# A change to a kernel

A Trainium2 kernel in raw Bass. Each change is traced through the code before it is run; then its result is given, and at the end why.

## The inputs

From the reference program:

~~~python
D_MODEL = 1024
BATCH = 1
SEQ = 256
DEPTH = 1
SSD_HEADS = 16
SSD_HEAD_DIM = 64
SSD_INNER = SSD_HEADS * SSD_HEAD_DIM
SSD_GROUPS = 2
SSD_STATE = 128
SSD_CONV = 4
SSD_CHUNK = 128
CONV_CH = SSD_INNER + 2 * SSD_GROUPS * SSD_STATE
SB_HEADS = 8
SB_HEAD_DIM = 64
SB_INNER = SB_HEADS * SB_HEAD_DIM
SB_BLOCK = 128
N_BRANCH = 2
MEM_LEN = 256
XA_HEADS = 4
XA_HEAD_DIM = 128
XA_INNER = XA_HEADS * XA_HEAD_DIM
N_EXPERTS = 32
TOP_K = 4
D_FF = D_MODEL
SWIGLU_LIMIT = 7.0
SWIGLU_ALPHA = 1.702
MOE_BLOCK = 256
EPS = 1e-6
SPLIT_Z = SSD_INNER
SPLIT_XBC = SPLIT_Z + CONV_CH
SPLIT_DT = SPLIT_XBC + SSD_HEADS
SPLIT_Q = SPLIT_DT + SB_INNER
SPLIT_K = SPLIT_Q + SB_INNER
SPLIT_V = SPLIT_K + SB_INNER
N_IN = SPLIT_V + N_BRANCH * D_MODEL
kernel_name = "hybrid_ssd_stickbreak_moe_block"
~~~

The reference program's inputs, by name, type and shape:

~~~text
x: float32 [1, 256, 1024]
mem: float32 [1, 256, 1024]
g_mix: float32 [1, 1024]
w_in: float32 [1, 1024, 6160]
conv_w: float32 [1, 4, 1536]
conv_b: float32 [1, 1536]
dt_bias: float32 [1, 16]
a_log: float32 [1, 16]
d_skip: float32 [1, 16]
g_ssd: float32 [1, 1024]
w_ssd_out: float32 [1, 1024, 1024]
w_sb_out: float32 [1, 512, 1024]
w_out: float32 [1, 1024, 1024]
g_xattn: float32 [1, 1024]
g_mem: float32 [1, 1024]
w_xq: float32 [1, 1024, 512]
w_xkv: float32 [1, 1024, 1024]
w_xo: float32 [1, 512, 1024]
g_moe: float32 [1, 1024]
w_router: float32 [1, 1024, 32]
b_router: float32 [1, 32]
w_gu: float32 [1, 32, 1024, 2048]
b_gu: float32 [1, 32, 2048]
w_down: float32 [1, 32, 1024, 1024]
b_down: float32 [1, 32, 1024]
g_final: float32 [1024]
~~~

## The kernel

This version passes the check below. Parts that the changes do not touch are left out, as marked.

~~~python
from contextlib import ExitStack
import numpy as np
import concourse.bass as bass
from concourse import mybir
F32 = mybir.dt.float32
F32R = mybir.dt.float32r
BF16 = mybir.dt.bfloat16
U32 = mybir.dt.uint32
I32 = mybir.dt.int32
ALU = mybir.AluOpType
ACT = mybir.ActivationFunctionType
AX = mybir.AxisListType
P = 128
D = 1024
T = 256
TB = T // P
KD = D // P
EPS = 1e-6
H_SSD, PD, NST, GRP = 16, 64, 128, 2
# ... lines 20 to 23 left out
H_XA, DX = 4, 128
NE, TOPK, FF = 32, 4, 1024
# ... lines 26 to 32 left out
RING = 12
CH = 2048
SW = 512
# ... lines 36 to 42 left out
PAIRS = 10
OLD_PAIRS = 8
GU_PR = KD // 2
EXP_PR = GU_PR + FF // P // 4
# ... lines 47 to 63 left out
for _n, _s in enumerate(STRIPES):
    FIRST.setdefault(_s[0], _n)
CHUNKS = [(n, c) for n, st in enumerate(STRIPES) for c in range(st[3] // 4)]
CHUNKS.remove((FIRST["xv"], 1))
CHUNKS.insert(CHUNKS.index((FIRST["xq"], 1)) + 1, (FIRST["xv"], 1))
CHUNK_AT = {c: i for i, c in enumerate(CHUNKS)}
FRONT_CH = len(CHUNKS)
EMPTIED = sorted(range(len(STRIPES)), key=lambda n: CHUNK_AT[(n, STRIPES[n][3] // 4 - 1)])
def emptied(n):
    if STRIPES[n][0] == "xbc":
        return "conv", 4 * (n + 1)
    before = EMPTIED[:EMPTIED.index(n) + 1]
    return STRIPES[n][5], sum(STRIPES[i][5] == STRIPES[n][5] and STRIPES[i][0] != "xbc" for i in before)
def products_done(n):
    return CHUNK_AT[(n, STRIPES[n][3] // 4 - 1)] + 1
SPLIT = 3
KT = 4
RING_SPLIT = RING - 2 * SPLIT - 1
LO_DVE = 2
LAST_RAW = FRONT_CH - RING_SPLIT
X_SLOT, HALF_SLOT = RING_SPLIT, RING_SPLIT + 1
def slot(m):
    return m % RING_SPLIT
def filled(m):
    return 16 * sum(slot(i) == slot(m) for i in range(m + 1))
LO_HALF = KT // 2
def lo_tile(m, k):
    if m == 0:
        return ("dve", k + 1) if k < LO_HALF else ("pool", k - LO_HALF + 1)
    if m < LO_DVE:
        return "dve", KT * m - LO_HALF + k + 1
    return "pool", LO_HALF + KT * (m - LO_DVE) + k + 1
def lo_counts(m):
    return dict(lo_tile(m, k) for k in range(KT))
def lo_count(m):
    return lo_tile(m, KT - 1)
def hi_count(m, k):
# ... lines 101 to 129 stand in the diff
XLO = {TR_MERGED: (2, 4)}
K_BANK = (5, 7, 4, 6)
SQUARED = {"x": 1, "y": 5, "mem": 7, "h1": 8, "h2": 10, "final0": 11, "final1": 12}
ROW_MIX, ROW_XATTN, ROW_MEM, ROW_SSD = 0, KD, 2 * KD, 3 * KD
ROW_CW = 4 * KD
ROW_CB = ROW_CW + CONV * NCB
ROWS = ROW_CB + NCB
def build(nc, x, mem, g_mix, w_in, conv_w, conv_b, dt_bias, a_log, d_skip, g_ssd, w_ssd_out,
          w_sb_out, w_out, g_xattn, g_mem, w_xq, w_xkv, w_xo, g_moe, w_router, b_router,
          w_gu, b_gu, w_down, b_down, g_final, out):
    mats = {"w_in": w_in[0], "w_xkv": w_xkv[0], "w_ssd_out": w_ssd_out[0], "w_sb_out": w_sb_out[0],
            "w_out": w_out[0], "w_xq": w_xq[0], "w_xo": w_xo[0]}
    ctx = ExitStack()
    with ctx:
        def sb(name, shape, dt=F32):
            return ctx.enter_context(nc.sbuf_tensor(name, shape, dt))
        def sem(name):
            return ctx.enter_context(nc.semaphore(name))
        def aligned():
            return -(-nc.sbuf_base // 32) * 32
        aligned_of = {}
        ring_at = aligned()
        ring = sb("ring", [P, RING, CH])
        h_at = aligned()
        h = sb("h", [P, TB, D])
        nT_at = aligned()
        nT = sb("nT", [P, KD, T])
        once = nc.alloc_sbuf_tensor_at("once", [P, 2, CH], F32, offset=h_at)
        xT_hi = nc.alloc_sbuf_tensor_at("xT_hi", [P, KD, T], F32R, offset=ring_at + RING_SPLIT * CH * 4)
        xT_lo = nc.alloc_sbuf_tensor_at("xT_lo", [P, KD, T], F32R, offset=nT_at)
# ... lines 160 to 170 stand in the diff
        kv = sb("kv", [P, CH])
        small = sb("small", [P, CH])
# ... lines 173 to 185 stand in the diff
        u_strict = sb("u_strict", [P, P])
        front_tri = sb("front_tri", [P, 4, P])
        nones, u_incl, l_strict, nl_incl = (front_tri[:, i, :] for i in range(4))
        identx = sb("identx", [P, TABW])
        iota_s = sb("iota_s", [P, SLOTS])
        iota_e = sb("iota_e", [P, NE])
        wr = sb("wr", [P, KD, NE])
        gmoe = sb("gmoe", [P, KD])
        head_rows = sb("head_rows", [P, 3, H_SSD])
        brt = sb("brt", [P, NE])
        ss = sb("ss", [P, 16])
        mhalf = sb("mhalf", [P, 4])
        lg = sb("lg", [P, TB, NE])
        top8 = sb("top8", [P, TB, 8])
        idx8 = sb("idx8", [P, TB, 8], U32)
        idxf = sb("idxf", [P, TB, TOPK])
        g4 = sb("g4", [P, TB, TOPK])
        rsm = sb("rsm", [P, 8])
        xas = sb("xas", [P, 3, 2 * H_XA])
        mask = sb("mask", [P, TB, NE])
        gate_d = sb("gate_d", [P, TB, NE])
        gateT = sb("gateT", [2 * NE, TB, P])
        cnt_f = sb("cnt_f", [P, 1])
        cnt_i = sb("cnt_i", [P, 1], I32)
        w_dt = nc.alloc_sbuf_tensor_at("w_dt", [P, KD, H_SSD], F32, offset=aligned_of["xs"])
        w_dt_hi, w_dt_lo = (nc.alloc_sbuf_tensor_at(f"w_dt_{part}", [P, KD, H_SSD], F32R,
                                                    offset=aligned_of["junk"] + i * KD * H_SSD * 4)
                            for i, part in enumerate(("hi", "lo")))
        mem_lo = nc.alloc_sbuf_tensor_at("mem_lo", [P, KD, T], F32R, offset=aligned_of["xs"])
        mem_hi = nc.alloc_sbuf_tensor_at("mem_hi", [P, KD, T], F32R, offset=kv_at)
        sb_hi = nc.alloc_sbuf_tensor_at("sb_hi", [P, SB_IN // P, T], F32R, offset=aligned_of["qT"])
        sb_lo = nc.alloc_sbuf_tensor_at("sb_lo", [P, SB_IN // P, T], F32R, offset=aligned_of["scr"])
        o_hi, o_lo = (nc.alloc_sbuf_tensor_at(f"o_{name}", [P, H_XA, T], F32R,
                                              offset=aligned_of["scr"] + i * H_XA * T * 4)
                      for i, name in enumerate(("hi", "lo")))
        kT = kv[:, 0:D].rearrange("p (c t) -> p c t", t=T)
        v = kv[:, D:].rearrange("p (b d) -> p b d", b=TB)
# ... lines 223 to 228 left out
        z = xbuf[:, 0:TB * D].rearrange("p (b d) -> p b d", b=TB)
        xw = xbuf[:, TB * D:TB * D + D]
        merged = z
        xdt = xn
        memx = xn
        xkT = xn[:, 0, :].rearrange("p (c t) -> p c t", t=T)
        xv = xn[:, 1, :].rearrange("p (b d) -> p b d", b=TB)
        dfac = scr[:, 0:2, :]
        efac = scr[:, 2:4, :]
        s0 = scr[:, 0:2, :]
        dtT = scr[0:H_SSD, 2, 0:T]
        gfac = scr2
        SBC = 3 * P
        xcf = xcT[:].rearrange("p c t -> p (c t)")
        sp = [xcf[:, 768 * i:768 * (i + 1)].rearrange("p (a b) -> p a b", a=2) for i in range(2)]
        wsb = [xcf[:, 768 * (2 + i):768 * (3 + i)].rearrange("p (a b) -> p a b", a=2) for i in range(2)]
        xqT = kT
        hn2 = xn
        prob = xbuf[:, 0:TB * D].rearrange("p (u m) -> p u m", m=T)
        probT = small[:].rearrange("p (h m t) -> p h m t", h=H_XA, m=TB)
        rankx, gatex = (junk_t[:, i * TB * TABW:(i + 1) * TB * TABW].rearrange("p (b e) -> p b e", b=TB)
                        for i in range(2))
        bgu = front_tri[:].rearrange("p a b -> p (a b)")
        bdn = h[:, 0, 0:SW]
        gfin = h[:, 1, :]
        xgT = [xs[:].rearrange("p b d -> p (b d)").rearrange("p (k s) -> p k s", k=KD),
               nT]
        gl = xbuf[:, 0:512]
        ul = xbuf[:, 512:1024]
        sg = xbuf[:, 1024:1536]
        actv = xbuf[:, 1536:2048]
        actT = xbuf[:, 2048:2560].rearrange("p (c s) -> p c s", c=4)
        yb = xbuf[:, 2560:3072]
        onehot = scr[:, 0, :].rearrange("p (b e s) -> p b e s", b=TB, e=GE)
        gatehot = scr[:, 1:3, :].rearrange("p b (e u s) -> p b e u s", e=GE, u=2)
        oh4 = scr[:, 2, 0:TB * TOPK * NE].rearrange("p (b j e) -> p b j e", b=TB, j=TOPK)
        ohg = xbuf[:, 2048:2048 + TB * TOPK * NE].rearrange("p (b j e) -> p b j e", b=TB, j=TOPK)
# ... lines 266 to 288 stand in the diff
        x_in, prm_in, dtw_in, mem_in, late_in, moe_in, gf_in = map(
            sem, ("x_in", "prm_in", "dtw_in", "mem_in", "late_in", "moe_in", "gf_in"))
        slot_full = [sem(f"slot_full{i}") for i in range(RING_SPLIT)]
        pair_full = [sem(f"pair_full{i}") for i in range(PAIRS)]
        over_full = [sem(f"over_full{i}") for i in range(OLD_PAIRS)]
        chunk_used = sem("chunk_used")
        consts = sem("consts")
        sq_done = sem("sq_done")
        rstd, mean_sq = sem("rstd"), sem("mean_sq")
        hi_ready, xhi_ready, xlo_ready = sem("hi_ready"), sem("xhi_ready"), sem("xlo_ready")
        lo_ready = {"dve": sem("lo_ready_dve"), "pool": sem("lo_ready_pool")}
        normed, normed_act, sq_dve = sem("normed"), sem("normed_act"), sem("sq_dve")
        tr_done, tr_out = sem("tr_done"), sem("tr_out")
        x_hi, x_hi_dve, x_lo, y_hi, y_lo, m_hi, m_lo, h_hi, h_lo = map(
            sem, ("x_hi", "x_hi_dve", "x_lo", "y_hi", "y_lo", "m_hi", "m_lo", "h_hi", "h_lo"))
        table_in = sem("table_in")
        pt_done, pcol_ready = sem("pt_done"), sem("pcol_ready")
        tap_out, conv_done, silu_done = sem("tap_out"), sem("conv_done"), sem("silu_done")
        stripe_out = {"act": sem("stripe_out_act"), "dve": sem("stripe_out_dve"), "conv": conv_done}
        dt_hi, dt_lo, dt_chan, dt_taken = map(sem, ("dt_hi", "dt_lo", "dt_chan", "dt_taken"))
        dt_proj, dt_raw, dt_exp, dt_log, a_ready, da_ready = map(
            sem, ("dt_proj", "dt_raw", "dt_exp", "dt_log", "a_ready", "da_ready"))
        cs_done, cs_exp, cb_done, cbm_ready = map(sem, ("cs_done", "cs_exp", "cb_done", "cbm_ready"))
        xs_tr, xs_out, xdt_ready = sem("xs_tr"), sem("xs_out"), sem("xdt_ready")
        d_ready, seg_done, e_ready, g_ready, ydiag = map(
            sem, ("d_ready", "seg_done", "e_ready", "g_ready", "ydiag"))
        y_taken = sem("y_taken")
        xw_ready, st_done, st_out, yoff_done, yoff_taken = map(
            sem, ("xw_ready", "st_done", "st_out", "yoff_done", "yoff_taken"))
        silu_z, gate_sig, y_full = sem("silu_z"), sem("gate_sig"), sem("y_full")
        sb_lg, sb_exp, sb_log, sb_sp, sb_acc, sb_min, sb_w, sb_wm, sb_o, sb_out = map(
            sem, ("sb_lg", "sb_exp", "sb_log", "sb_sp", "sb_acc", "sb_min", "sb_w", "sb_wm", "sb_o", "sb_out"))
        xa_lg, xa_max, xa_exp, xa_prob, xa_tr, xa_trout, xa_o, xa_oout, xa_olo = map(
            sem, ("xa_lg", "xa_max", "xa_exp", "xa_prob", "xa_tr", "xa_trout", "xa_o", "xa_oout", "xa_olo"))
        xq_half, xq_out, xa_trout_dve, xo_half, h2_added, h2_act, h2_dve, wr_ready = map(
            sem, ("xq_half", "xq_out", "xa_trout_dve", "xo_half", "h2_added", "h2_act", "h2_dve", "wr_ready"))
        rt_done, rt_max, rt_exp, rt_mask, rk_done, rk_ready, gt_out = map(
            sem, ("rt_done", "rt_max", "rt_exp", "rt_mask", "rk_done", "rk_ready", "gt_out"))
        hot_ready, gathered, gather_out = sem("hot_ready"), sem("gathered"), sem("gather_out")
        gl_ready, gu_read, sg_ready, act_ready = map(
            sem, ("gl_ready", "gu_read", "sg_ready", "act_ready"))
        ht_done, ht_out, at_done, at_out, yb_ready, comb_done, y_done, yb_last, up_ready, \
            gatehot_made, sel_ready = map(
            sem, ("ht_done", "ht_out", "at_done", "at_out", "yb_ready", "comb_done", "y_done",
                  "yb_last", "up_ready", "gatehot_made",
                  "sel_ready"))
        dve_step, act_step = sem("dve_step"), sem("act_step")
        out_sem, out_ready = sem("out_sem"), sem("out_ready")
        tail_full, seeded, bdn_in, once_in = sem("tail_full"), sem("seeded"), sem("bdn_in"), sem("once_in")
        block = ctx.enter_context(nc.Block())
        def low_part(eng, ops, name, m, tiles=range(KT)):
            eng.wait_ge(slot_full[slot(m)], filled(m))
            for k in tiles:
                eng.wait_ge(hi_ready, hi_count(m, k))
                c = slice(k * SW, (k + 1) * SW)
                ops.tensor_tensor(w_lo[:, m % SPLIT, c], ring_slot(m)[:, c], w_hi[:, m % SPLIT, c],
                                  ALU.subtract).then_inc(lo_ready[name], 1)
        def overflow_cond(eng):
            eng.wait_ge(rk_ready, 2)
# ... lines 348 to 356 stand in the diff
                if tail is None:
                    sp_.dma_start(dst, src).then_inc(full, 16)
                else:
# ... lines 360 to 381 stand in the diff
                sp_.dma_start(prow[row:row + n, :], vec[0].rearrange("(k p) -> k p", p=P)).then_inc(prm_in, 16)
            sp_.dma_start(prow[ROW_CW:ROW_CB, :],
                          conv_w[0].rearrange("j (k p) -> (j k) p", p=P)).then_inc(prm_in, 16)
            for m, (n, c) in enumerate(CHUNKS):
                _, mat, col, _, _, _ = STRIPES[n]
                if m >= RING_SPLIT:
                    for eng, count in lo_counts(m - RING_SPLIT).items():
                        sp_.wait_ge(lo_ready[eng], count)
                src = mats[mat][c * 4 * P:(c + 1) * 4 * P, col:col + SW]
                sp_.dma_start(ring_slot(m).rearrange("p (k n) -> p k n", k=4),
                              src.rearrange("(k p) n -> p k n", p=P)).then_inc(slot_full[slot(m)], 16)
                if m == RING_SPLIT - 1:
                    sp_.dma_start(w_dt[:], w_in[0, :, COL_DT:COL_Q].rearrange("(k p) n -> p k n", p=P)
                                  ).then_inc(dtw_in, 16)
# ... lines 396 to 437 stand in the diff
                        sp_.dma_start(bdn[quadrant(half), :], b_down[0, :, half * SW:(half + 1) * SW]
                                      ).then_inc(bdn_in, 16)
                    sp_.dma_start(gfin, g_final.partition_broadcast(P)).then_inc(gf_in, 16)
                for c in range(DN_PR):
                    if n >= 2:
                        m = dn_at(n - 1, c)
                        pair_free(m)
                        fetch_down(main_pair(m), n - 1, c, main_full(m),
                                   tail_full if m == MAIN_PR - 1 else None)
            def overflow_pairs(it, g):
                for j in range(BODY):
                    for c in range(EXP_PR):
                        m = j * EXP_PR + c
                        sp_.wait_ge(chunk_used, it * STEP_PR + (FRONT_CH + MAIN_PR + m - OLD_PAIRS + 1))
                        w, full = pair_home(m % OLD_PAIRS), over_full[m % OLD_PAIRS]
                        if c < GU_PR:
                            fetch_gate_up(w, g * BODY + j, c, full)
                        else:
                            fetch_down(w, g * BODY + j, c - GU_PR, full)
            with sp_.If(overflow_cond(sp_)):
                sp_.wait_ge(chunk_used, FRONT_CH + MAIN_PR)
                with sp_.Fori(0, NPASS - 1) as p_:
                    with sp_.Fori(0, NIT) as g:
                        overflow_pairs(p_ * NIT + g, g)
            for b in range(TB):
                sp_.wait_ge(out_ready, b + 1)
                sp_.dma_start(out[0, b * P:(b + 1) * P, :], xn[:, b, :]).then_inc(out_sem, 16)
            sp_.wait_ge(out_sem, 16 * TB)
        @block.gpsimd
        def _(pool):
            def root(name, c0, cols, width, dve_sums=0):
                pool.wait_ge(sq_done, SQUARED[name])
                if dve_sums:
                    pool.wait_ge(sq_dve, dve_sums)
                s = ss[:, c0:c0 + cols]
                nc.gpsimd.tensor_scalar(s, s, 1.0 / width, EPS, ALU.mult, ALU.add).then_inc(mean_sq, 1)
# ... lines 474 to 477 left out
            nc.gpsimd.memset(ident[:], 0.0).then_inc(consts, 1)
# ... lines 479 to 482 left out
            nc.gpsimd.affine_select(out=ident[:], in_=ident[:], compare_op=ALU.not_equal, fill=1.0, base=0,
                                    pattern=[[-1, P]], channel_multiplier=1).then_inc(consts, 1)
            for dst, src, pat, cm, op in ((u_incl, ones, 1, -1, ALU.is_ge), (u_strict, ones, 1, -1, ALU.is_gt),
                                          (l_strict, ones, -1, 1, ALU.is_gt), (nl_incl, nones, -1, 1, ALU.is_ge)):
                nc.gpsimd.affine_select(out=dst[:], in_=src[:], compare_op=op, fill=0.0, base=0,
# ... lines 488 to 496 left out
            pool.wait_ge(late_in, 48)
            nc.gpsimd.tensor_tensor(wr[:], wr[:], gmoe[:].unsqueeze(2).broadcast_to([P, KD, NE]),
                                    ALU.mult).then_inc(wr_ready, 1)
            pool.wait_ge(wr_ready, 1)
            for i in range(4):
                one = ident[quadrant(i), quadrant(i)]
# ... lines 503 to 517 left out
            for m in range(38, FRONT_CH):
# ... lines 519 to 524 left out
        def _(pe):
            mm = nc.tensor.matmul
            xT, memT2, sbT2, oT2 = (xT_hi, xT_lo), (mem_hi, mem_lo), (sb_hi, sb_lo), (o_hi, o_lo)
            def stripe(n, src, parts=(0, 1), tr=None, tiles=None, blocks=range(TB)):
                _, _, _, kt, layout, _ = STRIPES[n]
                b0 = 2 * (n % 2)
                if n >= 2 and parts[0] == 0 and blocks[0] == 0:
                    eng, count = emptied(n - 2)
                    pe.wait_ge(stripe_out[eng], count)
                if tr is not None and parts[0] == 0:
                    pe.wait_ge(xlo_ready, XLO[tr][0])
                for c in parts if kt > 4 else (0,):
                    if tr is not None and c:
                        pe.wait_ge(xlo_ready, XLO[tr][1])
                    if layout == "channel":
                        channel_products(n, src, c, b0, tiles)
                    else:
                        token_products(n, src, c, b0, tiles, blocks)
            def low_tile(m, k):
                eng, count = lo_tile(m, k)
                pe.wait_ge(lo_ready[eng], count)
            def pairs(m, src):
                hi, lo = (w[:, m % SPLIT, :].rearrange("p (k n) -> p k n", k=4) for w in (w_hi, w_lo))
                return [(hi, src[0]), (lo, src[0]), (hi, src[1])]
            def channel_products(n, src, c, b0, tiles):
                passes = pairs(CHUNK_AT[(n, c)], src)
# ... lines 551 to 567 left out
            def first_products(c, b0, passes):
                m = CHUNK_AT[(0, c)]
                for q in (0, 2, 1):
                    w, a = passes[q]
                    for k in range(4):
# ... lines 573 to 576 left out
                        elif q == 2:
# ... lines 578 to 586 left out
            def head_products(n, b, passes):
                for q, (w, a) in enumerate(passes):
                    if b == 0 and q == 2:
                        pe.wait_ge(xa_olo, 2)
                    for k in range(4):
# ... lines 592 to 595 left out
                        elif b == 0 and q == 0:
# ... lines 597 to 600 left out
            def token_products(n, src, c, b0, tiles, blocks=range(TB)):
                passes = pairs(CHUNK_AT[(n, c)], src)
# ... lines 603 to 617 left out
                elif n == FIRST["xo"] + 1:
                    i.then_inc(xo_half, 1)
            def transposes(n, src):
                for half in range(2):
                    for b in range(TB):
                        if half == 0:
                            pe.wait_ge(normed, NORMED[n])
                        for k in range(4):
                            i = nc.tensor.transpose(ps[:, 4 + 2 * b + half, k * P:(k + 1) * P],
                                                    src[:, b, (4 * half + k) * P:(4 * half + k + 1) * P], ident[:])
                        i.then_inc(tr_done, 1)
            def pair_transposes(src, quarters):
                for j in quarters:
                    for k in (2 * j, 2 * j + 1):
                        for b in range(TB):
                            i = nc.tensor.transpose(ps[:, K_BANK[j], k % 2 * T + b * P:k % 2 * T + (b + 1) * P],
                                                    src[:, b, k * P:(k + 1) * P], ident[:])
                    i.then_inc(tr_done, 1)
            def ones_products(times, bank=2):
                for _ in range(times):
                    mm(ps[:, bank, 0:P], ones[:], ones[:], start=True, stop=True)
# ... lines 639 to 642 left out
            nc.tensor.transpose(ps[:, 3, 0:ROWS], prow, ident[0:ROWS, 0:ROWS]).then_inc(pt_done, 1)
# ... lines 644 to 659 left out
            for b in range(TB):
                i = nc.tensor.transpose(ps[:, 4, b * H_SSD:(b + 1) * H_SSD], dtT[:, b * P:(b + 1) * P],
                                        ident[0:H_SSD, 0:H_SSD])
# ... lines 663 to 675 left out
            def xs_transposes(half):
                if half:
                    pe.wait_ge(xs_out, 2)
                for b in range(TB):
                    for k in range(4):
                        i = nc.tensor.transpose(ps[:, 6 + b, k * P:(k + 1) * P],
                                                xcT[:, 4 * half + k, b * P:(b + 1) * P], ident[:])
# ... lines 683 to 687 left out
            for g in range(GRP):
                i = nc.tensor.transpose(ps[:, 4, g * P:(g + 1) * P], xcT[:, 8 + g, 0:P], ident[:])
# ... lines 690 to 736 left out
            def sb_logits(i):
# ... lines 738 to 740 left out
                elif i == 1:
# ... lines 742 to 812 left out
            stripe(FIRST["out"], xT, tr=TR_MERGED)
            stripe(FIRST["out"] + 1, xT, parts=(0,), tr=TR_MERGED)
            pe.wait_ge(stripe_out["dve"], emptied(FIRST["out"])[1])
            pair_transposes(h, (0, 1))
            stripe(FIRST["out"] + 1, xT, parts=(1,), tr=TR_MERGED)
            stripe(FIRST["xv"], memT2, parts=(0,))
            pe.wait_ge(stripe_out["dve"], emptied(FIRST["out"] + 1)[1])
            pair_transposes(h, (2, 3))
            stripe(FIRST["xq"], xT, tiles=h_lo)
            for hd in range(H_XA):
                if hd == 0:
                    pe.wait_ge(xq_out, 1)
                elif hd == 2:
                    pe.wait_ge(stripe_out["act"], emptied(FIRST["xq"])[1])
                for b in range(TB):
                    i = mm(ps[:, 4 + hd, b * T:(b + 1) * T], xqT[:, hd, b * P:(b + 1) * P], xkT[:, hd, :],
                           start=True, stop=True)
                i.then_inc(xa_lg, 1)
            stripe(FIRST["xv"], memT2, parts=(1,))
            for hd in range(H_XA):
                pe.wait_ge(xa_prob, hd + 1)
                for mb in range(TB):
                    for b in range(TB):
                        i = nc.tensor.transpose(ps[:, 4 + hd, mb * T + b * P:mb * T + (b + 1) * P],
                                                prob[:, 2 * hd + b, mb * P:(mb + 1) * P], ident[:])
                i.then_inc(xa_tr, 1)
            for hd in range(H_XA):
                if hd == 0:
                    pe.wait_ge(stripe_out["act"], emptied(FIRST["xv"])[1])
                pe.wait_ge(xa_trout_dve if hd < 2 else xa_trout, hd % 2 + 1)
                for mb in range(TB):
                    i = mm(ps[:, 4 + hd // 2, (hd % 2) * T:(hd % 2 + 1) * T], xv[:, mb, hd * DX:(hd + 1) * DX],
                           probT[:, hd, mb, :], start=(mb == 0), stop=(mb == TB - 1))
                if hd % 2:
                    i.then_inc(xa_o, 1)
            n = FIRST["xo"]
            stripe(n, oT2)
# ... lines 850 to 859 stand in the diff
                    i = mm(ps[:, 6 + b, 0:NE], nT[:, k, b * P:(b + 1) * P], wr[:, k, :],
                           start=(k == 0), stop=(k == KD - 1))
                return i
            pe.wait_ge(stripe_out["dve"], emptied(n)[1])
            h_transposes(0, 0, 4)
            h_transposes(0, 1, 5)
            token_products(n + 1, oT2, 0, 2 * ((n + 1) % 2), None, blocks=(1,))
            pe.wait_ge(wr_ready, 1)
            pe.wait_ge(h2_act, 1)
            router(0, 0)
            pe.wait_ge(h2_added, 1)
            pe.wait_ge(h2_dve, 1)
            h_transposes(1, 0, 5)
            router(0, 1)
            pe.wait_ge(h2_added, 2)
            h_transposes(1, 1, 4)
            pe.wait_ge(h2_act, 2)
            router(1, 0).then_inc(rt_done, 1)
            pe.wait_ge(h2_dve, 2)
            router(1, 1).then_inc(rt_done, 1)
            def bias(e):
                for i in range(4):
                    q, half = i // 2, i % 2
                    mm(ps[64 * half:64 * half + 64, 4 + q, :], sel[quadrant(i), e, :], bgu[quadrant(i), :],
                       start=True, stop=False, skip_group_check=True)
            ones_products(WARM[2], 4)
            pe.wait_ge(rt_mask, 2)
            mm(ps[:, 7, 0:NE], u_strict[:], mask[:, 0, :], start=True, stop=True)
            mm(ps[:, 7, NE:2 * NE], ones[:], mask[:, 0, :], start=True, stop=False)
            mm(ps[:, 7, NE:2 * NE], u_strict[:], mask[:, 1, :], start=False, stop=True).then_inc(rk_done, 1)
            pe.wait_ge(moe_in, 64)
            pe.wait_ge(sel_ready, 1)
            bias(0)
            def gather(k0, bank=7):
                for k in range(2):
                    for b in range(TB):
                        i = mm(ps[:, bank, k * T:(k + 1) * T], hn2[:, b, (k0 + k) * P:(k0 + k + 1) * P],
                               onehot[:, b, :, :].rearrange("p e s -> p (e s)"), start=(b == 0), stop=(b == 1))
                i.then_inc(gathered, 1)
            def first_gather(k0):
# ... lines 900 to 902 left out
                elif k0 > 2:
                    pe.wait_ge(gather_out, k0 // 2 - 1)
                gather(k0, 7 - k0 // 2 % 2)
            def turn_gates():
# ... lines 907 to 910 left out
                for b in range(TB):
                    for half in range(2):
                        t = mm(ps[quadrant(half), 6, b * P:(b + 1) * P], gate_d[:, b, :], ident[:],
# ... lines 914 to 928 left out
            def gate_up(j, homes, with_gathers=False, between=None):
                xg = xgT[j // GE]
                for k in range(KD):
                    if with_gathers and k % 2 == 0:
                        pe.wait_ge(gather_out, k // 2 + 1)
                    if k % 2 == 0:
                        full, count, gu = homes(k // 2)
                        pe.wait_ge(full, count)
# ... lines 937 to 949 left out
            def down(homes, tail=False):
                for k in range(FF // P):
                    if k % 4 == 0:
                        full, count, w = homes(k // 4)
                        pe.wait_ge(full, count)
# ... lines 955 to 964 left out
            def main_home(m):
                return main_full(m), pair_filled(m), main_pair(m)
            def turn_hot(j):
                for b in range(TB):
                    i = nc.tensor.transpose(ps[:, 6, b * P:(b + 1) * P],
                                            gatehot[:, b, j % GE].rearrange("p u s -> p (u s)"), ident[:])
                i.then_inc(ht_done, 1)
            def turn_act():
                for c in range(4):
                    i = nc.tensor.transpose(ps[:, 7, c * P:(c + 1) * P], actv[:, c * P:(c + 1) * P], ident[:])
# ... lines 975 to 981 left out
            for n in range(NE):
# ... lines 983 to 985 left out
                elif n % GE == 0:
                    pe.wait_ge(gather_out, n + GE)
                gate_up(n % BODY, lambda c, n=n: main_home(gu_at(n, c)), with_gathers=n == 0,
# ... lines 989 to 1000 left out
                down(lambda c, n=n: main_home(dn_at(n - 1, c)))
# ... lines 1002 to 1018 left out
                elif 4 <= n < NE - 1:
# ... lines 1020 to 1026 left out
            down(lambda c: main_home(dn_at(NE - 1, c)), tail=True)
            def overflow_experts(it):
                def over_home(m):
                    return (over_full[m % OLD_PAIRS],
                            it * (16 * STEP_PR // OLD_PAIRS) + 16 * (m // OLD_PAIRS + 1), pair_home(m % OLD_PAIRS))
                for j in range(BODY):
# ... lines 1033 to 1035 left out
                    gate_up(j, lambda c: over_home(j * EXP_PR + c))
# ... lines 1037 to 1051 left out
                    down(lambda c: over_home(j * EXP_PR + GU_PR + c))
# ... lines 1053 to 1063 left out
        def _(act):
            af = nc.scalar.activation
            count = [0]
            def step(ins):
                count[0] += 1
                ins.then_inc(act_step, 1)
                act.wait_ge(act_step, count[0])
            sq = [0]
            def squares(src, c0):
# ... lines 1073 to 1075 left out
                af(junk[:, 0:src.shape[1]], src, ACT.Square, accum_out=ss[:, c0:c0 + 1]).then_inc(sq_done, 1)
            split = [0]
            def splits_to(last):
                for m in range(split[0], min(last + 1, FRONT_CH)):
# ... lines 1080 to 1084 left out
            def normalise(dst, src, c0, rstds):
                act.wait_ge(rstd, rstds)
                af(dst[:, 0], src[:, 0], ACT.Copy, scale=ss[:, c0:c0 + 1]).then_inc(normed_act, 1)
            def empty(n, func=ACT.Copy, scale=1.0, ahead=True):
# ... lines 1089 to 1094 left out
                src = ps[:, b0:b0 + 2, :]
                if layout == "channel":
                    src = src.rearrange("p b (c t) -> p (b c) t", t=T)
# ... lines 1098 to 1102 left out
                return af(dst, src, func, scale=scale).then_inc(stripe_out["act"], 1)
# ... lines 1104 to 1131 left out
            for n in range(3):
# ... lines 1133 to 1135 left out
                for cb in range(4):
                    c = 4 * n + cb
                    src = ps[:, 2 * (n % 2) + cb // 2, (cb % 2) * T:(cb % 2 + 1) * T]
                    af(xcT[:, c, :], src, ACT.Identity, bias=pcol[:, ROW_CB + c:ROW_CB + c + 1],
# ... lines 1140 to 1185 left out
            def sb_softplus(pair):
# ... lines 1187 to 1194 left out
                count[0] += 2
                act.wait_ge(act_step, count[0])
                for i in pair:
                    af(sp[i % 2], sp[i % 2], ACT.Exp, scale=-1.0).then_inc(act_step, 1)
                count[0] += 2
                act.wait_ge(act_step, count[0])
# ... lines 1201 to 1271 left out
            def h2_copy(half, bank):
                act.wait_ge(tr_done, 4 * TR_H2 + 2 * half + 1)
                af(nT[:, 4 * half:4 * half + 4, 0:P], ps[:, bank, :].rearrange("p (k t) -> p k t", k=4),
# ... lines 1275 to 1283 left out
            for b in range(TB):
                af(paired(hn2)[:, b], pair_rows(h)[:, b], ACT.Copy, scale=ss[:, 10 + b:11 + b]).then_inc(normed_act, 1)
# ... lines 1286 to 1318 left out
        def _(dve):
            V = nc.vector
            count = [0]
            def step(ins):
                count[0] += 1
                ins.then_inc(dve_step, 1)
                dve.wait_ge(dve_step, count[0])
            def squares(dst, src, c0):
                V.tensor_tensor_reduce(out=dst[:, 1, :], in0=src[:, 1, :], in1=src[:, 1, :], scale=1.0, scalar=0.0,
                                       op0=ALU.mult, op1=ALU.add,
                                       accum_out=ss[:, c0 + 1:c0 + 2]).then_inc(sq_dve, 1)
            def normalise(dst, src, c0, blocks=(1,)):
                for b in blocks:
                    V.tensor_scalar(dst[:, b], src[:, b], ss[:, c0 + b:c0 + b + 1], None,
# ... lines 1333 to 1580 left out
            def h2_copy(half, bank):
                dve.wait_ge(tr_done, 4 * TR_H2 + 2 * half + 2)
                V.tensor_copy(nT[:, 4 * half:4 * half + 4, P:2 * P],
                              ps[:, bank, :].rearrange("p (k t) -> p k t", k=4)).then_inc(h2_dve, 1)
            def next_sel(col):
                V.tensor_copy(sel, identx[:, bass.ds(col, GE)].unsqueeze(2)
# ... lines 1587 to 1596 left out
            dve.wait_ge(late_in, 48)
# ... lines 1598 to 1614 left out
            def next_onehot(col, ins_sem):
                for b in range(TB):
                    i = V.tensor_tensor(onehot[:, b], iota_b,
                                        rankx[:, b, bass.ds(col, GE)].unsqueeze(2).broadcast_to([P, GE, SLOTS]),
# ... lines 1619 to 1621 left out
            def take_gathered(buf, k0, bank=7):
                g = gmoe[:, k0:k0 + 2].unsqueeze(2).broadcast_to([P, 2, T])
                V.tensor_tensor(buf[:, k0:k0 + 2, :], ps[:, bank, :].rearrange("p (k s) -> p k s", k=2), g,
# ... lines 1625 to 1643 left out
            def selections(gr, n):
                dve.wait_ge(hot_ready, gr + 1)
                for b in range(TB):
                    i = V.tensor_tensor(gatehot[:, b],
                                        onehot[:, b].unsqueeze(2).broadcast_to([P, GE, 2, SLOTS]),
                                        gatex[:, b, bass.ds(gr * GE, GE)].unsqueeze(2).unsqueeze(2)
# ... lines 1650 to 1671 left out
            for n in range(NE):
# ... lines 1673 to 1676 left out
                activations(n, FRONT_CH + gu_at(n, GU_PR))
# ... lines 1678 to 1682 left out
                elif n in (2, 3):
                    dve.wait_ge(gathered, 2 * n + 1)
                    take_gathered(xgT[1], GATHERED_IN[n][0])
                elif 4 <= n < NE - 1:
# ... lines 1687 to 1690 left out
                if n > 0:
                    take_down(FRONT_CH + dn_at(n - 1, DN_PR), n - 1 if n > 1 else None).then_inc(yb_ready, 1)
# ... lines 1693 to 1695 left out
            def overflow_experts(it):
                for j in range(BODY):
                    n = it * BODY + (NE + j)
                    take_down(it * STEP_PR + (FRONT_CH + MAIN_PR + j * EXP_PR), n - 1).then_inc(yb_ready, 1)
                    if j % GE == 0:
                        selections(it * 2 + (NIT * 2 + j // GE), n)
                    activations(n, it * STEP_PR + (FRONT_CH + MAIN_PR + j * EXP_PR + GU_PR))
# ... lines 1703 to 1706 left out
            with dve.If(overflow_cond(dve)):
# ... lines 1708 to 1712 left out
                dve.wait_ge(chunk_used, FRONT_CH + NPASS * NE * EXP_PR)
                dve.wait_ge(comb_done, NPASS * NE - 1)
            take_down(FRONT_CH + NE * EXP_PR, NE - 1).then_inc(yb_last, 1)
            whole = [ps[:, 2 * b:2 * b + 2, :].rearrange("p a d -> p (a d)") for b in range(TB)]
            dve.wait_ge(gf_in, 16)
            for b in range(TB):
                dve.wait_ge(rstd, 6 + b)
                V.scalar_tensor_tensor(out=xn[:, b, :], in0=whole[b], scalar=ss[:, 12 + b:13 + b], in1=gfin,
                                       op0=ALU.mult, op1=ALU.mult).then_inc(out_ready, 1)
_INS = ["x", "mem", "g_mix", "w_in", "conv_w", "conv_b", "dt_bias", "a_log", "d_skip", "g_ssd", "w_ssd_out",
        "w_sb_out", "w_out", "g_xattn", "g_mem", "w_xq", "w_xkv", "w_xo", "g_moe", "w_router", "b_router",
        "w_gu", "b_gu", "w_down", "b_down", "g_final"]
# ... lines 1725 to 1737 left out
~~~

## The check

Each version is built for the chip and then run in the instruction-level simulator with its race detector on. The run must end, and the outputs must be finite and agree with the reference within bounds. A version can fail by a data race, a semaphore race, a deadlock, NaN or inf, wrong values, a read of memory that it has not written, or a refusal by the build. The simulator fills memory that was never written with NaN and refuses most reads of bytes that still belong to an earlier tile.

## Change 1, to the kernel above

~~~diff
--- before.py
+++ after.py
@@ -101,29 +101,40 @@
     return k + 1 if m == 0 else KT + m
 def halves_pair(m):
     return (HALF_SLOT + 2 * (m % SPLIT)) // 2
-KV_SMALL, GATES = RING // 2, RING // 2 + 1
-PAIR_ORDER = [GATES, 1, X_SLOT // 2, halves_pair(FRONT_CH - 3), KV_SMALL, 0,
-              halves_pair(FRONT_CH - 2), halves_pair(FRONT_CH - 1)]
+QUADS = 5
+RING_QUADS = RING // 4
+KV_QUAD, SPARE_QUAD = RING_QUADS, RING_QUADS + 1
+QUAD_ORDER = [KV_QUAD, 0, 1, 2, SPARE_QUAD]
 STEP_PR = BODY * EXP_PR
 assert (LAST_RAW % RING_SPLIT, RING_SPLIT, X_SLOT) == (2, 5, 5)
 assert STEP_PR % OLD_PAIRS == 0
-assert sorted(PAIR_ORDER) == list(range(OLD_PAIRS)) and PAIR_ORDER[0] == GATES
+assert PAIRS == 2 * QUADS and halves_pair(FRONT_CH - 3) == 3 and halves_pair(FRONT_CH - 1) == 5
 DN_PR = EXP_PR - GU_PR
-SPARE_PR, XCQ_PR = OLD_PAIRS, OLD_PAIRS + 1
 MAIN_PR = NE * EXP_PR
 def gu_at(n, c):
     return c if n == 0 else n * EXP_PR - DN_PR + c
+DOWN_QUAD = (EXP_PR + GU_PR) // 2 % 3
 def dn_at(n, c):
     return (n + 1) * EXP_PR - DN_PR + GU_PR + c if n < NE - 1 else MAIN_PR - DN_PR + c
 ONCE = PAIRS
 GATHERED_IN = {n: (4 * (n - 2), 4 * (n - 2) + 2) if n in (2, 3) else (2 * (n % GE),) for n in range(2, NE - 1)}
-def turn(m):
-    return m if m < ONCE else m - 1
+EARLY = [(0, 3), (1, 0), (1, 1), (0, 2), (0, 0), (1, 2), (1, 3)]
+HALVED = 5 * QUADS
+LAST_WHOLE = MAIN_PR // 2 - 1 - 4
+def home(m):
+    return 2 * (m // 2 % QUADS) + (0 if m == ONCE + 1 else m % 2)
+def whole(quad):
+    return HALVED <= quad <= LAST_WHOLE and quad % 3 != DOWN_QUAD
+def pair_sem(m):
+    return home(m) - home(m) % 2 if whole(m // 2) else home(m)
 def pair_filled(m):
-    return 16 if m == ONCE else 16 * (turn(m) // PAIRS + 1)
+    if m == ONCE:
+        return 16
+    return 16 * sum(i != ONCE and pair_sem(i) == pair_sem(m) and not (whole(i // 2) and i % 2)
+                    for i in range(m + 1 if not whole(m // 2) else m - m % 2 + 1))
 def last_user(m):
-    r = turn(m) - PAIRS
-    return r if r < ONCE else r + 1
+    return max(i for i in range(m - m % 2) if i != ONCE and (home(i) == home(m) or whole(m // 2) and
+                                                               home(i) // 2 == home(m) // 2))
 TR_X, TR_Y, TR_MEM, TR_MERGED, TR_H1, TR_H2 = range(6)
 NORMED = [1, 3, 5, 7]
 WARM = (18, 8, 10)
@@ -160,11 +171,13 @@
         w_parts = nc.alloc_sbuf_tensor_at("w_parts", [P, SPLIT, 2, CH], F32R, offset=ring_at + HALF_SLOT * CH * 4)
         w_hi, w_lo = w_parts[:, :, 0, :], w_parts[:, :, 1, :]
         xbuf = sb("xbuf", [P, 3072])
+        spare_at = aligned()
+        spare = sb("spare", [P, 2, CH])
         xcT_at = aligned()
         xcT = sb("xcT", [P, NCB, T])
         aligned_of["qT"] = aligned()
         qT = sb("qT", [P, H_SB // 2, T])
-        xcq = nc.alloc_sbuf_tensor_at("xcq", [P, 2, CH], F32, offset=xcT_at)
+        spare_quad = nc.alloc_sbuf_tensor_at("spare_quad", [P, 4, CH], F32, offset=spare_at)
         aligned_of["xs"] = aligned()
         xs = sb("xs", [P, TB, D])
         kv_at = aligned()
@@ -173,13 +186,11 @@
         gates_at = aligned()
         gates = sb("gates", [P, TB, 2 * D])
         xn = sb("xn", [P, TB, D])
-        kv_small = nc.alloc_sbuf_tensor_at("kv_small", [P, 2, CH], F32, offset=kv_at)
-        gates_pair = nc.alloc_sbuf_tensor_at("gates_pair", [P, 2, CH], F32, offset=gates_at)
+        kv_quad = nc.alloc_sbuf_tensor_at("kv_quad", [P, 4, CH], F32, offset=kv_at)
         aligned_of["scr"] = aligned()
         scr = sb("scr", [P, 4, 512])
         aligned_of["junk"] = aligned()
         junk_t = sb("junk", [P, 2 * TB * TABW])
-        spare = sb("spare", [P, 2, CH])
         pcol = sb("pcol", [P, ROWS])
         ident = sb("ident", [P, P])
         ones = sb("ones", [P, P])
@@ -266,23 +277,21 @@
         hotT = scr[:, 3, 2 * P:4 * P].rearrange("p (b t) -> p b t", b=TB)
         sel = scr[:, 3, 0:GE * SLOTS].rearrange("p (e s) -> p e s", e=GE)
         def pair_rows(t):
-            return t[:].rearrange("p b (c q k) -> p b c k q", q=P, k=2)
+            return t[:].rearrange("p b (c q k) -> p b c k q", q=P, k=4)
         def paired(t):
-            return t[:].rearrange("p b (c k q) -> p b c k q", k=2, q=P)
+            return t[:].rearrange("p b (c k q) -> p b c k q", k=4, q=P)
         def ring_slot(m):
             return ring[:, slot(m), :]
+        def quad_home(q):
+            r = QUAD_ORDER[q]
+            return {KV_QUAD: kv_quad, SPARE_QUAD: spare_quad}[r][:, :, :] if r >= RING_QUADS else \
+                ring[:, 4 * r:4 * r + 4, :]
         def pair_home(q):
-            if q == SPARE_PR:
-                return spare[:, :, :]
-            if q == XCQ_PR:
-                return xcq[:, :, :]
-            r = PAIR_ORDER[q]
-            return ({KV_SMALL: kv_small, GATES: gates_pair}[r][:, :, :] if r >= RING // 2
-                    else ring[:, 2 * r:2 * r + 2, :])
+            return quad_home(q // 2)[:, 2 * (q % 2):2 * (q % 2) + 2, :]
         def main_pair(m):
-            return once[:, :, :] if m == ONCE else pair_home(turn(m) % PAIRS)
+            return once[:, :, :] if m == ONCE else pair_home(home(m))
         def main_full(m):
-            return once_in if m == ONCE else pair_full[turn(m) % PAIRS]
+            return once_in if m == ONCE else pair_full[pair_sem(m)]
         def quadrant(i):
             return slice(NE * i, NE * i + NE)
         ps = ctx.enter_context(nc.psum_tensor("ps", [P, 8, 512], F32))
@@ -348,9 +357,13 @@
             return eng.value_load(cnt_i[0:1, 0:1], min_val=0, max_val=T) > SLOTS
         @block.sync
         def _(sp_):
+            def gate_up_rows(e, quad):
+                src = w_gu[0, bass.ds(e, 1), quad * 4 * P:(quad + 1) * 4 * P, :]
+                return src.rearrange("e (p k) n -> p (e k) n", p=P)
             def fetch_gate_up(w, e, c, full):
-                src = w_gu[0, bass.ds(e, 1), c * 2 * P:(c + 1) * 2 * P, :]
-                sp_.dma_start(w, src.rearrange("e (p k) n -> p (e k) n", p=P)).then_inc(full, 16)
+                sp_.dma_start(w, gate_up_rows(e, c // 2)[:, 2 * (c % 2):2 * (c % 2) + 2, :]).then_inc(full, 16)
+            def fetch_quad(m, e, c):
+                sp_.dma_start(quad_home(m // 2 % QUADS), gate_up_rows(e, c // 2)).then_inc(main_full(m), 16)
             def fetch_down(w, e, c, full, tail=None):
                 src = w_down[0, bass.ds(e, 1), c * 4 * P:(c + 1) * 4 * P, :].rearrange("e (p k) n -> p (e k) n", p=P)
                 dst = w.rearrange("p a (k n) -> p (a k) n", k=2)
@@ -360,22 +373,23 @@
                     sp_.dma_start(dst[:, 0:2, :], src[:, 0:2, :]).then_inc(full, 16)
                     sp_.dma_start(dst[:, 2:4, :], src[:, 2:4, :]).then_inc(tail, 16)
             def first_free(q):
-                if PAIR_ORDER[q] in (0, 1):
-                    eng, count = lo_count(FRONT_CH - 1 if PAIR_ORDER[q] == 0 else LAST_RAW + 1)
+                r, late = QUAD_ORDER[q // 2], q % 2
+                if r == 0:
+                    eng, count = lo_count(LAST_RAW + 1 if late else FRONT_CH - 1)
                     sp_.wait_ge(lo_ready[eng], count)
-                elif PAIR_ORDER[q] == X_SLOT // 2:
+                elif r == 1 and not late:
                     eng, count = lo_count(LAST_RAW + 2)
                     sp_.wait_ge(lo_ready[eng], count)
                     sp_.wait_ge(chunk_used, products_done(FIRST["xq"]))
-                elif PAIR_ORDER[q] == KV_SMALL:
+                elif r == KV_QUAD and not late:
                     sp_.wait_ge(xa_lg, H_XA)
                     sp_.wait_ge(chunk_used, products_done(FIRST["xv"]))
                     sp_.wait_ge(xa_o, 2)
-                elif PAIR_ORDER[q] == GATES:
+                elif r == KV_QUAD:
                     sp_.wait_ge(stripe_out["dve"], emptied(FIRST["sb_out"] + 2)[1])
-                else:
+                elif r != SPARE_QUAD:
                     sp_.wait_ge(chunk_used, next(m for m in range(FRONT_CH - SPLIT, FRONT_CH)
-                                                 if PAIR_ORDER[q] == halves_pair(m)) + 1)
+                                                 if 2 * r + late == halves_pair(m)) + 1)
             sp_.dma_start(h[:], x[0].rearrange("(b p) d -> p b d", p=P)).then_inc(x_in, 16)
             for row, vec, n in ((ROW_MIX, g_mix, KD), (ROW_XATTN, g_xattn, KD), (ROW_MEM, g_mem, KD),
                                 (ROW_SSD, g_ssd, KD), (ROW_CB, conv_b, NCB)):
@@ -396,42 +410,50 @@
                     for i, vec in enumerate((dt_bias, a_log, d_skip)):
                         sp_.dma_start(head_rows[:, i, :], vec[0].partition_broadcast(P)).then_inc(dtw_in, 16)
                 if m == RING_SPLIT + 1:
-                    sp_.dma_start(wr[:].rearrange("p (c k) n -> p c k n", k=2),
-                                  w_router[0].rearrange("(c p k) n -> p c k n", p=P, k=2)).then_inc(late_in, 16)
-                    sp_.dma_start(gmoe[:].rearrange("p (c k) -> p c k", k=2),
-                                  g_moe[0].rearrange("(c p k) -> p c k", p=P, k=2)).then_inc(late_in, 16)
+                    sp_.dma_start(wr[:].rearrange("p (c k) n -> p c k n", k=4),
+                                  w_router[0].rearrange("(c p k) n -> p c k n", p=P, k=4)).then_inc(late_in, 16)
+                    sp_.dma_start(gmoe[:].rearrange("p (c k) -> p c k", k=4),
+                                  g_moe[0].rearrange("(c p k) -> p c k", p=P, k=4)).then_inc(late_in, 16)
                     sp_.dma_start(brt[:], b_router[0].partition_broadcast(P)).then_inc(late_in, 16)
                 if m == CHUNK_AT[(FIRST["gate"] + 3, 1)]:
                     sp_.wait_ge(ydiag, 8)
                     sp_.wait_ge(xw_ready, 1)
                     sp_.dma_start(memx[:], mem[0].rearrange("(b p) d -> p b d", p=P)).then_inc(mem_in, 16)
                 if m == CHUNK_AT[(FIRST["xk"], 0)]:
-                    fetch_down(pair_home(SPARE_PR), 0, 0, pair_full[SPARE_PR])
+                    fetch_down(main_pair(dn_at(0, 0)), 0, 0, main_full(dn_at(0, 0)))
                 if m == CHUNK_AT[(FIRST["xk"], 1)]:
                     sp_.wait_ge(sb_o, 4)
                     for i in range(4):
                         sp_.dma_start(bgu[quadrant(i), :], b_gu[0, :, i * SW:(i + 1) * SW]).then_inc(moe_in, 16)
                 if m == CHUNK_AT[(FIRST["xv"], 0)]:
                     sp_.wait_ge(chunk_used, products_done(FIRST["sb_out"] + 2))
-                    fetch_down(pair_home(XCQ_PR), 0, 1, pair_full[XCQ_PR])
+                    fetch_down(main_pair(dn_at(0, 1)), 0, 1, main_full(dn_at(0, 1)))
                 if m == CHUNK_AT[(FIRST["xq"], 0)]:
-                    first_free(PAIR_ORDER.index(GATES))
-                    fetch_gate_up(main_pair(0), 0, 0, main_full(0))
+                    first_free(1)
+                    fetch_gate_up(main_pair(1), 0, 1, main_full(1))
             def pair_free(m):
-                if m < OLD_PAIRS:
-                    first_free(m)
+                if m < dn_at(0, 0):
+                    first_free(home(m))
                 elif m == ONCE:
                     sp_.wait_ge(seeded, TB)
                     sp_.wait_ge(tr_done, 4 * TR_H2 + 4)
                     sp_.wait_ge(rt_done, TB)
                 else:
                     sp_.wait_ge(chunk_used, FRONT_CH + last_user(m) + 1)
-            for n in range(NE + 1):
+            for n, c in EARLY:
+                m = gu_at(n, c)
+                pair_free(m)
+                fetch_gate_up(main_pair(m), n, c, main_full(m))
+            for n in range(2, NE + 1):
                 for c in range(GU_PR):
-                    if n < NE and (n, c) != (0, 0):
+                    if n < NE:
                         m = gu_at(n, c)
-                        pair_free(m)
-                        fetch_gate_up(main_pair(m), n, c, main_full(m))
+                        if not whole(m // 2):
+                            pair_free(m)
+                            fetch_gate_up(main_pair(m), n, c, main_full(m))
+                        elif c % 2 == 0:
+                            pair_free(m)
+                            fetch_quad(m, n, c)
                 if n == 4:
                     sp_.wait_ge(chunk_used, FRONT_CH + ONCE + 1)
                     for half in range(2):
@@ -850,10 +872,8 @@
             pe.wait_ge(stripe_out[emptied(n - 1)[0]], emptied(n - 1)[1])
             token_products(n + 1, oT2, 0, 2 * ((n + 1) % 2), None, blocks=(0,))
             def h_transposes(half, b, bank):
-                for c in range(2):
-                    for k in range(2):
-                        i = nc.tensor.transpose(ps[:, bank, (2 * c + k) * P:(2 * c + k + 1) * P],
-                                                pair_rows(h)[:, b, 2 * half + c, k, :], ident[:])
+                for k in range(4):
+                    i = nc.tensor.transpose(ps[:, bank, k * P:(k + 1) * P], pair_rows(h)[:, b, half, k, :], ident[:])
                 i.then_inc(tr_done, 1)
             def router(half, b):
                 for k in range(4 * half, 4 * half + 4):
~~~

### Trace

1. Hunks in order.
- Constants: the pair order becomes five quads. `DOWN_QUAD`, `EARLY`, `HALVED`, `LAST_WHOLE`, `home`, `whole`, `pair_sem`, `pair_filled` and `last_user` are new or rewritten; they index `pair_full` and the weight buffers.
- Allocation: `spare` moves in front of `xcT`; `spare_quad` replaces `xcq`, and `kv_quad` replaces `kv_small` and `gates_pair`.
- Views: `pair_rows` and `paired` go from k=2 to k=4; `quad_home` is new, and `pair_home`, `main_pair` and `main_full` are rewritten.
- Sync: `gate_up_rows` and `fetch_quad` are new; `first_free` is renumbered.
- Sync front: `wr` and `gmoe` load with k=4; early fetches of pairs 8, 9 and 1 go through `main_pair`.
- Sync main loop: `EARLY`, then n from 2, with whole-quad fetches.
- PE: `h_transposes` uses four k per half.

2. Indices. `GU_PR` = 8 // 2 = 4, `EXP_PR` = 4 + 1024 // 128 // 4 = 6, `DN_PR` = 2, `MAIN_PR` = 192. `gu_at(0,c)` = 0..3, `gu_at(1,c)` = 4..7, `dn_at(0,c)` = 8, 9, `gu_at(2,c)` = 10..13, `dn_at(1,c)` = 14, 15. `ONCE` = 10 is `gu_at(2,0)`. `home` maps 0..9 to themselves and 11 to 0; 12 goes to 2, 20 to 0 and 21 to 1.

3. Do the new buffers overlap anything live? `spare_quad` needs 32 KiB: `spare` 16, `xcT` 12 (12 x 256 x 4) and `qT` 4. Its first half is `spare`, and its second half starts at `xcT`, as `xcq` did. Pair 9 is fetched after `products_done(FIRST["sb_out"] + 2)`, the last reader of `sb_hi` in `qT`. `kv_quad` is `kv` 8 KiB, `small` 8 and `gates` 16. Lines right after `small` are partly left out, but the diff context shows `gates_at` following. Nothing overlaps here.

4. Does `first_free` wait for the right old users? `QUAD_ORDER` = [3, 0, 1, 2, 4]. Pair 0 (kv and small) waits on `xa_lg`, xv products and `xa_o`; pair 1 (gates) on the gate stripe. Pair 2 is ring slots 0 and 1: `LAST_RAW` % 5 = 2 makes these chunks `LAST_RAW`+3 and +4, and the wait is on `FRONT_CH - 1`. Pair 3 is slots 2 and 3, waiting on `LAST_RAW + 1`. Pair 4 is slots 4 and 5, waiting on `LAST_RAW + 2` and the xq products. Pairs 5, 6, 7 match `halves_pair` 3, 4, 5. Each region has its wait.

5. Is every early pair fetched once? `EARLY` has (0,3), (1,0), (1,1), (0,2), (0,0), (1,2), (1,3), that is pairs 3, 4, 5, 2, 0, 6, 7. Pairs 1, 8 and 9 go in the front. The loop then begins at n=2 with pair 10 in `once`. All twelve starting uses are covered, and none is doubled.

6. Do the k=4 row orders agree? `gate_up_rows` takes 512 rows as (p k) with four k per partition. `wr` and `gmoe` use (c p k) with k=4, and `paired(hn2)` and `pair_rows(h)` use k=4 over 1024 columns, so c=2. `h_transposes` half 0 takes c=0, k=0..3 into k tiles 0..3. Row 4q + k lands in tile k on both sides. The orders agree.

7. Counts before quad 25. `pair_filled(11)`: uses 0 and 11 of semaphore 0 give 32. `pair_filled(20)` = 48, `pair_filled(21)` on semaphore 1 = 32. `pair_filled(40)` = 80 and `pair_filled(41)` = 64. Each DMA gives 16 to its own semaphore, so all match. `last_user(11)` = 0 and `last_user(21)` = 1 are right.

8. Which quads does `whole` select? `quad % 3 != DOWN_QUAD` should leave out the down quads. `DOWN_QUAD = (EXP_PR + GU_PR) // 2 % 3` = 10 // 2 % 3 = 2. Yet `dn_at(n,0)` = 6n + 8, quad 3n + 4, remainder 1. Gate-up pairs start at 6n - 2, quads 3n - 1 and 3n, remainders 2 and 0. So `whole` is true for down quads and for the second gate-up quad, and false for the first. The formula omits the `- DN_PR` that `dn_at` contains.

9. Does that matter, given how downs are fetched? The gate-up loop tests `whole(m // 2)` and calls `fetch_quad` only for c=2, which moves both halves with one increment of 16; that is consistent. The down loop does not test it: `for c in range(DN_PR)` runs `pair_free(m)` and `fetch_down(main_pair(m), n - 1, c, main_full(m), ...)` for each half. `main_full(m)` is `pair_full[pair_sem(m)]`, and for a whole quad `pair_sem` returns the even home. Thus two DMAs each add 16 to one semaphore, while `pair_filled` leaves out the odd one through `not (whole(i // 2) and i % 2)`.

10. First instance: quad 25 is the first with `HALVED <= quad`, and 25 % 3 = 1. It is expert 7's down, m = 50 and 51, homes 0 and 1, both on `pair_full[0]`. Earlier uses 0, 11, 20, 30, 40 leave 80. `pair_filled(50)` = 96, and `pair_filled(51)` sums up to i = 50, also 96. The two DMAs bring the semaphore to 112.

11. What orders the PE's wait? `down` does `full, count, w = homes(k // 4)` then `pe.wait_ge(full, count)`, with 96 for both halves. Sync issues 50 and 51 one after the other; both `pair_free` calls wait only on old uses 40 and 41, so both can be in flight. The Trainium skill's DMA page says two DMAs in flight sharing one semaphore let a wait pass on increments of the later one, and that two DMAs are not ordered even on one queue. So 96 can be met by parts of 50 and parts of 51, and no wait requires 112 before half 51 is read. The wait for m = 50 is met first; the unordered read of home 1 comes afterwards.

12. Later instances. Quad 30 is m = 60 and 61, expert 10's second gate-up, remainder 0, fetched whole on `pair_full[0]`. `pair_filled(60)` = 112, which DMA 51 has already produced. That wait can be met before the quad is written. The surplus grows with each further down quad on a semaphore. Values only run high, so no PE wait starves and no deadlock follows from this.

13. The tail: m = 190 and 191 lie in quad 95, above `LAST_WHOLE` = 91, so they are not whole and `tail_full` keeps its meaning.

14. Weighing. The wrong remainder is certain on every schedule, starting at expert 7's down weights. At the wait for 96 on `pair_full[0]` two unordered DMAs can supply the increments, which is a semaphore race. The consequent unordered access to home 1 is a data race behind it, and wrong values come further behind. The forecast is a failure at the semaphore, with the data race as the nearest alternative.

Verdict before the run: it fails with a semaphore race (chance of passing: 4 in 100).

### Result

The version failed with a semaphore race.

~~~text
SemaphoreRace: PE (I-4100) waits for semaphore $112 pair_full0 >= 96, which can be met by SP (I-278) (incremented it to 96) and also by SP (I-280) (incremented it to 112): on hardware the wait may pass after either.
~~~

## Trying a fix

Steps 8 to 11 found it: `DOWN_QUAD` is 2 instead of 1, so quad 25, expert 7's down, counts as whole. SP I-278 and I-280 are its two fetches, raising `pair_full0` to 96 and 112 against PE's wait for 96. The remainder must match `dn_at`.

~~~diff
--- before.py
+++ after.py
@@ -114,5 +114,5 @@
 def gu_at(n, c):
     return c if n == 0 else n * EXP_PR - DN_PR + c
-DOWN_QUAD = (EXP_PR + GU_PR) // 2 % 3
+DOWN_QUAD = (EXP_PR - DN_PR + GU_PR) // 2 % 3
 def dn_at(n, c):
     return (n + 1) * EXP_PR - DN_PR + GU_PR + c if n < NE - 1 else MAIN_PR - DN_PR + c
~~~

`DOWN_QUAD` becomes 1. Uses 50 and 51 then have separate semaphores, with counts 96 and 80, and use 60's quad brings the first to 112. Both gate-up quads go whole from quad 26 to 90, each waiting for the later of its two old users, 43 for use 52. Printed counts and buffer lifetimes agree. The remaining risk is a fault beyond quad 25 that the race hid, or one in left-out readers of the k=4 layout. Chance of passing: 90 in 100.

The patched version passed the check.

The run confirms the remainder: with `DOWN_QUAD` at 1 each printed down half keeps its own semaphore, and the check passes; the patched version was not run on a chip. The patch cures the fault and gives up no part of the change: both gate-up quads of an expert, from quad 26 to 90, are now fetched whole, where the failing version fetched only the second one whole. The first one now waits for the later of its two old users, as `last_user` asks of every whole quad, while each down half again waits for its own old user alone. The run does not test the old-user waits or the k=4 layout one by one.

## Why change 1 failed

The deciding rule is the Trainium skill's, on its DMA page: two DMAs in flight on one semaphore let a wait pass before the earlier has landed. Before the change each pair had its own semaphore and one count of 16 per DMA. A chip could be harmed: no wait demands 112 before pair 51 is read, and pair 60's wait for 112 is already met by pair 51's DMA (not run).

The trace in hindsight. The forecast was right. Steps 8 to 11 decided it.

Step 11 is loose in "wait only on old uses 40 and 41": quad 25 is whole there, so `last_user` gives 41 for both 50 and 51, and the wait for 41 covers 40. Both DMAs may still be in flight together.

Step 12's second fault, pair 60's count of 112 met early, is absent from the patched version: pair 51 no longer adds to `pair_full[0]`, and uses 0, 11, 20, 30, 40, 50, 60 make 112.

Step 3 is false in "partly left out": the lines from `kv` through `small` to `gates` are all printed, two of them in the body and the rest in the diff. Step 4 says pair 1 waits "on the gate stripe", but the code waits for stripe `FIRST["sb_out"] + 2` to be emptied; the list `STRIPES`, which tells what that stripe is, stands in left-out lines, and step 3's "last reader" rests on the same lines. Step 5's "twelve" is a miscount: pairs 0 to 9 and pair 10 in `once` make eleven. The result does not settle the old-user waits of step 4 separately.

To carry over. When a change lets some transfers share one semaphore through a predicate on an index, compute that index for each kind of transfer and compare the number of DMAs issued with the increments the count formula assumes. Equal totals are not enough: a wait that counts only the first of two DMAs on one semaphore still races, unless the second's increment is ordered after that wait or after the first's increments. A wait for the total of both is safe.
